# A change to a kernel

A Trainium2 kernel in raw Bass. Each change is traced through the code before it is run; then its result is given, and at the end why.

## The inputs

From the reference program:

~~~python
D_MODEL = 1024
BATCH = 1
SEQ = 512
DEPTH = 4
CTX_LEN = 256
GRID_W = 64
N_MIXERS = 3
WIDTH = D_MODEL
POOL_WINDOWS = (2, 4, 8, 16)
N_POOL_GROUPS = 4
POOL_GROUP = WIDTH // N_POOL_GROUPS
HEAD_DIM = 64
N_HEADS = WIDTH // HEAD_DIM
WIN_ROWS_MAX = 8
WIN_COLS = 16
CONV_WIDTH = 3
EPS = 1e-6
N_POOL_LAYERS = (DEPTH + 2) // 3
N_NA_LAYERS = (DEPTH + 1) // 3
N_CONV_LAYERS = DEPTH // 3
DEPTH_2 = 2
AXIS_DIM = HEAD_DIM // 2
ATTN_WIDTH = D_MODEL // 2
N_Q_HEADS = ATTN_WIDTH // HEAD_DIM
N_KV_HEADS = N_Q_HEADS // 4
KV_WIDTH = N_KV_HEADS * HEAD_DIM
FOURIER_WIDTH = D_MODEL // 4
FOURIER_GROUP = 64
N_FOURIER_GROUPS = FOURIER_WIDTH // FOURIER_GROUP
GMLP_WIDTH = D_MODEL // 4
GMLP_HEAD = 64
N_GMLP_HEADS = GMLP_WIDTH // GMLP_HEAD
CHUNK = 128
Q_BLOCK = 128
MIX_WIDTH = ATTN_WIDTH + FOURIER_WIDTH + GMLP_WIDTH
IN_WIDTH = ATTN_WIDTH + 2 * KV_WIDTH + FOURIER_WIDTH + 2 * GMLP_WIDTH
D_FF = 4 * D_MODEL
ROPE_THETA = 10000.0
_drawn_inputs = setup_inputs
def setup_inputs(seed=0):
    out = dict(first_inputs(seed))
    for name, value in second_inputs(seed + 1).items():
        if name != "x":
            out[name + "_2"] = value
    return out
def setup_inputs(seed=0):
    import zlib
    import numpy as np
    out = dict(_drawn_inputs(seed))
    spreads = {}
    factors = {'ctx': 2.821,
     'norm_g': 4.098,
     'ada_b': 3.607,
     'na_rpb': 8.0,
     'conv_db': 8.0,
     'final_g': 2.781,
     'ctx_2': 5.621,
     'norm1_g_2': 8.0,
     'norm2_g_2': 4.55,
     'q_norm_g_2': 8.0,
     'k_norm_g_2': 8.0,
     'gmlp_v_g_2': 8.0,
     'b_spatial_2': 8.0}
    for name, (base, spread) in spreads.items():
        noise = np.random.default_rng([zlib.crc32(name.encode()), seed]).standard_normal(out[name].shape)
        drawn = base * np.exp(spread * noise) if base else spread * noise
        out[name] = __import__('jax').numpy.asarray(drawn.astype(out[name].dtype))
    for name, factor in factors.items():
        out[name] = (out[name] * factor).astype(out[name].dtype)
    return out
~~~

## The kernel

This version passes the check below. Parts that the changes do not touch are left out, as marked.

~~~python
from contextlib import ExitStack
import numpy as np
from concourse import mybir
P = 128
D = 1024
KT = D // P
TX, TC = 512, 256
TT = TX + TC
NT = TT // P
EPS = 1e-6
F32 = mybir.dt.float32
F32R = mybir.dt.float32r
ALU = mybir.AluOpType
ACT = mybir.ActivationFunctionType
AX = mybir.AxisListType
GRID_W, ROWS, WIN = 64, 8, 16
# ... lines 17 to 21 left out
UW = TX + TC + 4 * PADL
WINDOWS = (2, 4, 8, 16)
MASKED = -1e30
NA_CHUNKS = ((4, 5, 0, 1), (4, 5, 0, 1, 2), (4, 5, 2, 3, 1), (4, 5, 2, 3))
NA_PLACE = ((0, 1, 4, 5), (0, 1, 2, 4, 5), (4, 5, 1, 2, 3), (4, 5, 2, 3))
NA_BIAS_W = 5 * P
# ... lines 28 to 32 left out
CTX_SECT = {0, 1, 2, 3, 4} | set(range(12, 18)) | {18, 19}
class Step:
    def __init__(self, kind, T=None, m=None, src=None, ev=None, part=None, pair=None, grp=None, layer=None, sect=None,
                 nxT=0, k=None, g=None, c=None, x0=None, what=None, half=None, qt=None, st=None, eb=None, nk=None,
                 first=False, na=False, col=None, tile=None, q0=None, n0=None, nn=None, in_end=None, has_turn=False, late=False,
                 after=()):
        self.kind, self.T, self.m, self.src, self.ev, self.part, self.pair = kind, T, m, src, ev, part, pair
        self.grp, self.layer, self.sect, self.nxT, self.k, self.g, self.c = grp, layer, sect, nxT, k, g, c
        self.x0, self.what, self.half, self.qt, self.st, self.eb, self.nk = x0, what, half, qt, st, eb, nk
        self.first, self.na, self.col, self.tile, self.q0, self.n0, self.nn = first, na, col, tile, q0, n0, nn
        self.in_end, self.has_turn, self.after, self.late = in_end, has_turn, list(after), late
        self.turn, self.w, self.ada = None, None, []
        self.pt, self.reader, self.scores, self.trans, self.of, self.in_turn = 0, self, None, None, None, False
        self.partner, self.joined, self.back, self.fill = None, False, None, 0
# ... lines 47 to 49 left out
        self.tok, self.twin, self.split, self.prepares, self.rounds = None, None, None, None, None
# ... lines 51 to 53 left out
        self.both, self.twice = False, False
        self.behind = None
        self.rest_at, self.rests = None, []
        self.aside = False
def parts_of(s):
    if s.tok is not None:
        return [(int(s.tok[0] >= TX), *s.tok)]
    return [(0, 0, TX)] if s.T == TX else [(0, 0, TX), (1, TX, TC)]
HALVES = {TX: ((0, TC), (TC, TC)), TT: ((0, TX), (TX, TC))}
def scale_at(lo):
    return TX if lo == TC else lo
# ... lines 65 to 71 stand in the diff
    return "dve"
def plan():
    steps = []
    ada_queue = [(s, k) for s in range(N_SECT) for k in range(KT)]
    results = []
    def add(kind, **a):
        s = Step(kind, **a)
        s.i = len(steps)
        steps.append(s)
        return s
# ... lines 82 to 96 left out
    def half_unit(src, ev, T, part, m=0, **a):
        return add("unit" if part else "upart", src=src, ev=ev, T=T, m=m, part=part, has_turn=True, **a)
    def full(src, ev, T, m=0, after=(), chunks=1, **a):
        s = add("unit", src=src, ev=ev, T=T, m=m, part=None, has_turn=True, **a)
        s.after = list(after)
# ... lines 102 to 112 left out
    def first_norm(T, sect):
        st = add("nstat", T=T, g=0, sect=sect)
        back = add("back", T=T)
        st.after, back.after = [steps[st.i - 1]], [st]
        st.inline = back.inline = True
# ... lines 118 to 121 left out
        tiles = [add("ntile", T=T, k=k, g=0, sect=sect) for k in range(KT)]
        back.reader, tiles[0].back = tiles[-1], back
        add("cond_rows", k=0)
        return tiles
    def updated_norm(src, T, after, sect_u, g, sect, late=False):
# ... lines 127 to 129 left out
        def part(m, tok):
# ... lines 131 to 150 left out
                tiles[tok].append(add("ntile", T=T, k=k, g=g, sect=sect))
# ... lines 152 to 161 left out
        st = stat(a)
        st.rounds = st.prepares = at[KT - 3, b]
        back = spread(a, st)
# ... lines 165 to 176 left out
        back.inline = st_b.inline = back_b.inline = True
        return (a, tiles[a]), (b, tiles[b]), {3: [st_b], 6: [back_b]}
    def norm(T, g, sect):
# ... lines 180 to 182 left out
        back = add("back", T=T, g=g)
        tiles = [add("ntile", T=T, k=k, g=g, sect=sect) for k in range(KT)]
        back.reader, tiles[0].back = tiles[-1], back
# ... lines 186 to 208 left out
        for half in range(2):
# ... lines 210 to 226 left out
    sc, tr, pv, soft = {}, {}, {}, {}
    def na_scores(n, q, k):
        sc[n] = add("scores", na=True, pair=n // 8, half=n % 8 // 4, qt=n % 4, st=0, eb=n % 2, n0=n, nk=len(NA_CHUNKS[n % 4]))
        sc[n].after = [q, k]
    def na_trans(n):
        tr[n] = add("trans", na=True, eb=n % 2, col=n % 2 * P, nk=len(NA_CHUNKS[n % 4]), qt=n % 4)
        tr[n].after = [soft[n - 1]]
    def na_soft(n):
        soft[n] = add("soft", na=True)
        soft[n].scores, soft[n].trans = sc.get(n + 1), tr.get(n)
# ... lines 237 to 239 left out
    def na_pv(n):
        mm = add("pvmm", nk=NT, has_turn=True, na=True, qt=n % 4)
        mm.after = [soft[n + 1], vt]
        return mm
    def na_pv_out(n, mm):
        pv[n] = mm.reader = add("pv", na=True, pair=n // 8, tile=n // 8, half=n % 8 // 4, q0=n % 4 * P)
        pv[n].of = mm
# ... lines 247 to 250 left out
    vt = add("vtrans")
    vt.after = [made["v"]]
    early = []
    for n in range(n_steps):
# ... lines 255 to 257 left out
        if n + 1 < n_steps:
            src = cur if i == 7 else made
            na_scores(n + 1, src["q"], src["k"])
        if n % 2 == 0 and n:
            mm = na_pv(n - 2)
# ... lines 263 to 270 left out
        if i == 0 and t:
            vt = add("vtrans")
# ... lines 273 to 304 left out
    for L in range(2):
        both = L == 0
        T = TT if both else TX
        sect = SECT0[4 + L]
# ... lines 309 to 311 left out
        todo, rp = None, None
        def head_steps(u):
# ... lines 314 to 316 left out
            back = add("back", T=t)
# ... lines 318 to 328 left out
        if both:
            final = add("final", T=TX)
# ... lines 331 to 338 left out
        todo = sk
        for e, m, t in [("v", 0, TT)] + [("sq", m, T) for m in range(1, 4)] + [(e, m, T) for e in ("sf", "su", "sgv") for m in range(2)]:
            inside = []
            if e == "sq" and m == 1:
                vt = add("vtrans")
# ... lines 344 to 353 left out
            todo = sq if e == "v" else u if e in ("sq", "sgv") else None
# ... lines 355 to 361 left out
        def four1():
            if four:
                m, n0 = four.pop(0)
# ... lines 365 to 367 left out
        hn.after = [last_in]
# ... lines 369 to 372 left out
        def spgate(m):
# ... lines 374 to 376 left out
        back = add("back", T=T)
        four1()
        back.reader = hn_of["sgv", 1] = add("gnorm", T=T, m=1, layer=L)
        back.reader.back = back
# ... lines 381 to 387 left out
        todo = []
        for m in range(4):
            for half in range(2):
                for qt in range(4):
                    todo.append((m, half, qt, NT))
        n_full = len(todo)
        for m in range(4 if both else 0):
            for half in range(2):
# ... lines 396 to 426 stand in the diff
        for n in range(len(todo)):
            s_scores(n + 2)
            if n <= n_full:
                values = n - 4 if n % 2 == 0 and n >= 4 else None
            else:
# ... lines 432 to 444 stand in the diff
            s_pv_out(n, mm)
        ready = [pv_of[0], pv_of[1], pv_of[2], pv_of[3], mix[0], mix[1], gsp[0], gsp[1]]
        split = updated_norm("H", T, ready, sect + 2, 6 + L, sect + 3, late=True)
        for c in range(4):
            hid = [full("H", "mlp", T, m) for m in range(KT)]
# ... lines 450 to 459 left out
    turn, w = 0, 0
# ... lines 461 to 498 left out
        s.a1, s.d1 = a, d
    return steps, w, results
def build_blocks(nc, A, out):
    steps, n_units, results = plan()
    with ExitStack() as ctx:
        at = [DMA_SCRATCH + 128]
        def sb(name, shape, dt=F32, offset=None):
            size = int(np.prod(shape[1:])) * 4
            if offset is None:
                offset = at[0]
                at[0] += (size + 31) // 32 * 32
            return nc.alloc_sbuf_tensor_at(name, list(shape), dt, offset=offset)
# ... lines 511 to 513 left out
        BIAS = [sb(f"bias{n}", [P, NA_BIAS_W], F32, xc_at + n * NA_BIAS_W * 4) for n in range(3)]
        h_at = at[0]
        Hh, Hl = sb("h_hi", [P, KT, TT], F32R), sb("h_lo", [P, KT, TT], F32R)
# ... lines 517 to 521 left out
        CROW = sb("cond_rows", [P, 2, D])
# ... lines 523 to 527 left out
        T1, T2, T3, T4 = T
        IDN, ONES, BONES, PERM = (sb(n, [P, P]) for n in ("ident", "ones", "head_ones", "rope_swap"))
        CS = sb("dft64", [P, 2 * P])
        MOD = sb("modulation", [P, N_SECT, 2, KT])
        ADAB = sb("ada_bias", [P, N_SECT, KT])
        NG = sb("norm_gains", [P, 9, KT])
        CV, CVT, SC = sb("cond", [P, 4, KT]), sb("cond_tanh", [P, 4, KT]), sb("cond_silu", [P, 4, KT])
        PSC = sb("pool_scale", [P, 2, KT])
        CW = sb("conv_cols", [P, 4, KT])
# ... lines 537 to 543 stand in the diff
        def arena(name, shape, dt, off):
            return sb(name, shape, dt, ar + off)
        K1 = 1024
        Dh, Dl = arena("d_hi", [P, KT, TT], F32R, 0), arena("d_lo", [P, KT, TT], F32R, 24 * K1)
        G, U = arena("gate", [P, KT, TT], F32, 48 * K1), arena("u_padded", [P, UW], F32, 72 * K1)
        Oh, Ol = arena("o_hi", [P, KT, TX], F32R, 0), arena("o_lo", [P, KT, TX], F32R, 16 * K1)
        PTh, PTl = [arena("pt_hi0", [P, NT, 256], F32R, 32 * K1)], [arena("pt_lo0", [P, NT, 256], F32R, 38 * K1)]
# ... lines 551 to 563 left out
        OWN = [GV[:, n, :] for n in range(2)]
        GT = [x[:, 0:TT].rearrange("p (n f) -> p n f", f=P) for x in (T1, T3)]
        AB = arena("fourier_mid", [P, NT, 2, 256], F32, 32 * K1)
        ROPC, ROPS = (sb(x, [P, TX], F32, acc_at + n * TX * 4) for n, x in enumerate(("rope_cos", "rope_sin")))
        WS, BS = arena("w_spatial", [P, 512], F32, 62 * K1), arena("b_spatial", [P, 2, P], F32, 30 * K1)
# ... lines 569 to 575 stand in the diff
        ADX = [adx_a[:, n] if n < 12 else adx_b[:, n - 12] for n in range(2 * KT)]
        PS = ctx.enter_context(nc.psum_tensor("turns", [P, 2, 1024], F32))
        SP_ = ctx.enter_context(nc.psum_tensor("scores", [P, 2, 1024], F32))
        def sem(name):
            return ctx.enter_context(nc.semaphore(name))
        raw_landed = [sem(f"raw_landed{n}") for n in range(2)]
        w_rounded, w_split = sem("w_rounded"), sem("w_split")
        ada_landed = [sem(f"ada_landed{n}") for n in range(2)]
        ada_done = sem("ada_done")
        crow_in, crow_tanh, crow_made = sem("cond_rows_in"), sem("cond_rows_tanh"), sem("cond_rows_made")
        cond_in = sem("cond_in")
        adx_in = [sem(f"ada_first_in{n}") for n in range(2 * KT)]
        turn_mm = sem("turn_mm")
        score_mm = [sem(f"score_mm{n}") for n in range(2)]
        act_done, dve_done = sem("act_done"), sem("dve_done")
        for_dve, for_act = sem("piece_for_dve"), sem("piece_for_act")
# ... lines 592 to 598 stand in the diff
        turn_of_w = {}
        for s in steps:
            if s.kind == "unit":
                turn_of_w[s.w] = s.turn
        step_of_turn = {s.turn: s for s in steps if s.has_turn and s.kind != "upart"}
        by_kind = {}
        for s in steps:
            by_kind.setdefault(s.kind, []).append(s)
        pool_scaled, rows_cleared = sem("pooled_tile_scaled"), sem("ada_rows_cleared")
# ... lines 608 to 614 stand in the diff
        four_first = [s for s in by_kind["four1"] if s.m == 0 and s.n0 == 0]
        sk_steps = [s for s in by_kind["unit"] if s.ev == "sk"]
        def segs(t):
            return [(0, TX)] if t == TX else [(0, TX), (TX, TC)]
        def halves_of(s):
# ... lines 620 to 627 left out
        def blocks(ap, q0):
            return ap.rearrange("p (r b c) -> p b r c", b=4, r=ROWS, c=WIN)[:, q0 // P:q0 // P + 2]
        def paired(ap):
            return ap.rearrange("p (b r c) -> p b r c", b=2, r=ROWS, c=WIN)
        def score_at(qt):
            local = (len(NA_CHUNKS[qt]) - 2) * P
            return (TX - local, TX - local, TX) if qt < 2 else (TX - TC, TX, TX - TC)
# ... lines 635 to 640 left out
        keys_cleared = sem("key_rows_cleared")
        block = ctx.enter_context(nc.Block())
        @block.sync
        def _(sp):
# ... lines 645 to 647 left out
            for dst, src in ((ONES, "ones"), (IDN, "ident"), (BONES, "bones"), (PERM, "perm"), (CS, "dft64"), (ADAB, "adab"),
                             (NG, "normg"), (PSC, "psc"), (CW, "cw"), (HG, "hg"), (EDGE, "edge")):
                sp.dma_start(dst[:], A[src]).then_inc(consts_in, 16)
# ... lines 651 to 661 left out
            for s in steps:
# ... lines 663 to 675 left out
                if s is na_norm_end:
                    sp.wait_ge(dve_done, s.d1)
                    for n in range(2):
                        sp.dma_start(BIAS[n][:], A["bias"][n]).then_inc(bias_in[n], 16)
                if s.kind == "scores" and s.na and s.n0 + 2 < len(na_scores):
                    n = s.n0 + 2
                    if n >= 3:
                        sp.wait_ge(dve_done, na_scores[n - 3].reader.d1)
                    sp.dma_start(BIAS[n % 3][:], A["bias"][n]).then_inc(bias_in[n % 3], 16)
                if s is first_ctx2:
                    sp.wait_ge(dve_done, na_pv_end.d1)
                    sp.dma_start(Xc[:], A["ctxT_2"].rearrange("(k p) t -> p k t", p=P)).then_inc(ctx2_in, 16)
                if s in sk_steps:
                    L = sk_steps.index(s)
                    sp.wait_ge(dve_done, s.first_tile.d1)
# ... lines 691 to 693 left out
                    sp.dma_start(WS[:], A["wsp"][L]).then_inc(sp_in, 16)
                    sp.dma_start(BS[:], A["bsp"][L]).then_inc(sp_in, 16)
                if s in four_first:
                    sp.wait_ge(turn_mm, s.in_end.turn + 1)
                    sp.dma_start(DC[:], A["dft_cos"]).then_inc(dft_in, 16)
                    sp.dma_start(DS[:], A["dft_sin"]).then_inc(dft_in, 16)
            for m, s in enumerate(results):
                sp.wait_ge(dve_done, s.d1)
# ... lines 702 to 704 left out
        def _(pool):
            for s in steps:
                if s in sk_steps:
                    pool.wait_ge(*ended(s))
                    for h, r in enumerate(HEAD_ROWS):
# ... lines 710 to 718 stand in the diff
                    ins.then_inc(ex_scaled, 1)
        @block.tensor
        def _(pe):
            def wait_steps(after):
                a = max([x.a1 for x in after if ends_in(x) == "act"], default=0)
# ... lines 724 to 726 left out
                if d:
                    pe.wait_ge(dve_done, d)
# ... lines 729 to 737 left out
            last_scores = [None, None]
            def free_scores(b, s):
                if last_scores[b] is not None:
                    wait_steps([last_scores[b].reader])
                last_scores[b] = s
            def keep_warm(n, turn=None):
                if turn is not None:
                    wait_steps([step_of_turn[turn - 2].reader])
                    dst = PS[:, turn % 2, 0:256]
                else:
                    if last_scores[1] is not None:
                        wait_steps([last_scores[1].reader])
# ... lines 750 to 759 left out
            def tile(s, k, first, last, parts=None, final=1):
# ... lines 761 to 763 left out
                col = (s.grp * 2 + k if s.ev == "poolmix" else k) * P
# ... lines 765 to 767 left out
                if last and final and s.part != 0:
                    ins.then_inc(turn_mm, final)
            def head_step(s):
# ... lines 771 to 794 left out
                elif s.kind == "rope":
                    free_scores(1, s)
                    x = OWN[0] if s.own else T1
                    pe.matmul(SP_[:, 1, 0:TX], PERM[:], x[:, 0:TX], start=True, stop=True).then_inc(score_mm[1], 1)
                elif s.kind == "vtrans":
# ... lines 800 to 802 left out
                    else:
                        pe.wait_ge(na_rest_made, s.behind + 1)
# ... lines 805 to 832 left out
            def pair_by_parts(u, v):
                for tok, tiles in u.split:
                    both = [x for x in (u, v) if tok[0] < x.T]
# ... lines 836 to 879 left out
            for s in steps:
# ... lines 881 to 885 left out
                elif s.kind == "adape":
# ... lines 887 to 889 left out
                    pe.wait_ge(dve_done, 1)
                    pe.wait_ge(rows_cleared, 1)
                    for k in range(KT):
                        run_inside(s, k)
                        for sect in range(2):
                            pe.wait_ge(adx_in[2 * k + sect], 16)
                            for half in range(2):
# ... lines 897 to 899 left out
                                if k == KT - 1 and sect:
                                    ins.then_inc(turn_mm, 1)
# ... lines 902 to 910 left out
                elif s.kind == "nstat":
                    if s.tok is None and s.g != 0:
                        keep_warm(8)
                    if s.tok is None:
                        pe.wait_ge(dve_done, s.d0)
# ... lines 916 to 919 left out
                elif s.kind == "back":
                    if s.tok is None:
                        pe.wait_ge(dve_done, s.d0)
# ... lines 923 to 933 left out
                    ins.then_inc(score_mm[0], 1)
                elif s.kind == "vtrans":
                    head_step(s)
                elif s.kind == "scores":
                    wait_steps(s.after)
# ... lines 939 to 944 stand in the diff
                    q = slice(s.qt * P, s.qt * P + P)
                    if not s.na:
                        pe.wait_ge(keys_cleared, s.layer + 1)
                        qh, ql, kh, kl = SQh[:, s.pair], SQl[:, s.pair], SKh[s.half], SKl[s.half]
                    if s.both:
# ... lines 950 to 953 left out
                        ins.then_inc(score_mm[s.st], 1)
# ... lines 955 to 965 left out
                                ins = pe.matmul(SP_[:, s.st, lo:lo + sz], x[:, q], y[:, lo:lo + sz], start=n == 0, stop=n == 2)
                    ins.then_inc(score_mm[s.st], 1)
                elif s.kind == "trans":
                    if s.na:
                        wait_steps(s.after)
# ... lines 971 to 977 stand in the diff
                    for n in range(s.nk if s.both else 0):
                        for j in range(2):
                            e = (j * s.nk + n) * P
                            ins = pe.transpose(dst[:, (n * 2 + j) * P:(n * 2 + j + 1) * P], EX[s.eb][:, e:e + P], IDN[:])
# ... lines 982 to 988 left out
                    ins.then_inc(score_mm[1] if s.na else turn_mm, 1)
# ... lines 990 to 995 left out
                elif s.kind == "pvmm":
# ... lines 997 to 999 left out
                    if s.na:
                        wide = NA_CHUNKS[s.qt + 1 if s.qt == 0 else s.qt]
# ... lines 1002 to 1010 left out
                    if not s.in_turn:
                        ins.then_inc(turn_mm, 1)
                elif s.kind == "gtrans":
# ... lines 1014 to 1017 left out
                    ins.then_inc(turn_mm, 1)
                elif s.kind == "spgate":
                    wait_steps(s.after)
                    free_turn(s)
                    pe.wait_ge(sp_in, 64 * (s.layer + 1))
# ... lines 1023 to 1025 left out
                    ins.then_inc(turn_mm, 1)
                elif s.kind == "four1":
# ... lines 1028 to 1032 left out
                    ins.then_inc(turn_mm, 1)
                elif s.kind == "four2":
# ... lines 1035 to 1038 left out
                    for at, lo, size in halves_of(s):
                        for j, tab in enumerate((DC, DS)):
                            n0, nn, cols = lo // P, size // P, size // 2 + 1
# ... lines 1042 to 1045 left out
                    ins.then_inc(turn_mm, 1)
        @block.scalar
        def _(act):
            given, taken, own = [0], [0], [0]
            def give(ins):
                given[0] += 1
                ins.then_inc(for_dve, 1)
            def take():
                taken[0] += 1
                act.wait_ge(for_act, taken[0])
            def chain(ins):
                own[0] += 1
                ins.then_inc(act_own, 1)
                act.wait_ge(act_own, own[0])
            def done(ins):
                ins.then_inc(act_done, 1)
            def load_table(f):
                chain(act.activation(SQT[:], EPSC[:], f))
            def scores_in(b, s):
                act.wait_ge(score_mm[b], s.fill)
            def round_unit(w):
                if w < n_units:
                    act.wait_ge(raw_landed[w % 2], 16 * (w // 2 + 1))
                    if w >= 3:
                        act.wait_ge(turn_mm, turn_of_w[w - 3] + 1)
                    act.activation(Wh[:, w % 3, :], RAW[:, w % 2, :], ACT.Copy).then_inc(w_rounded, 1)
            prev = None
            for s in steps + [None]:
# ... lines 1074 to 1080 left out
                if prev is not None and prev.kind == "ntile" and prev.g == 0 and prev.k == KT - 1:
                    round_unit(2)
                if prev is not None and (prev.kind == "cond_rows" or prev.swapped):
                    n = 2 if prev.swapped else 1
                    act.wait_ge(crow_in, 32 * n)
                    if prev.swapped:
                        act.wait_ge(ada_done, KT * (SECT0[4] - 2))
                    for c in range(2):
                        if c:
# ... lines 1090 to 1103 stand in the diff
                    act.wait_ge(dve_done, s.behind_pool.d1)
                elif s.d0 and not by_piece:
                    act.wait_ge(dve_done, s.d0)
                if s.a0 and not by_piece:
                    act.wait_ge(act_done, s.a0)
                b = None if s.turn is None else s.turn % 2
                ps = None if b is None else bank_of(s)
                t = s.T
                if s.turn is not None:
                    act.wait_ge(turn_mm, s.turn + 1)
# ... lines 1114 to 1126 left out
                elif s.kind == "nstat":
                    scores_in(1, s)
                    n0, n1 = parts_of(s)[0][1] // P, sum(parts_of(s)[-1][1:]) // P
# ... lines 1130 to 1140 left out
                elif s.kind == "ntile":
                    act.wait_ge(tile_scaled, nth_tile[s])
                    src = (T1, T2)[s.k % 2]
                    for c, lo, sz in parts_of(s):
                        ins = act.activation(Hh[:, s.k, lo:lo + sz], src[:, lo:lo + sz], ACT.Identity,
                                             bias=MOD[:, s.sect, c, s.k:s.k + 1], scale=1.0)
# ... lines 1147 to 1153 left out
                elif s.kind == "rope":
# ... lines 1155 to 1158 left out
                    if s.what == "sk":
                        for h, r in enumerate(HEAD_ROWS):
                            give(act.activation(SKh[h][r, 0:t], y[r, 0:t], ACT.Copy))
                    else:
                        give(act.activation(SQh[:, s.m, 0:t], y[:, 0:t], ACT.Copy))
# ... lines 1164 to 1198 stand in the diff
                        take()
                        give(act.activation(blocks(Oh[r, s.tile, :], s.q0), paired(PVT[r, :]), ACT.Copy))
                    else:
                        give(act.activation(Hh[r, s.tile, s.q0:s.q0 + 256], ps[r, TT:TT + 256], ACT.Copy))
                elif s.kind == "gtrans":
                    done(act.activation(GT[s.m][:, 0:t // P, :], ps[:, 0:t].rearrange("p (n f) -> p n f", f=P), ACT.Copy))
                elif s.kind == "gsplit":
                    take()
                    give(act.activation(Hh[:, 6 + s.m, 0:t], (T2, T4)[s.m][:, 0:t], ACT.Copy))
                elif s.kind == "four1":
                    done(act.activation(AB[:, s.n0:s.n0 + s.nn, s.m, :],
                                        ps[:, 0:s.nn * 256].rearrange("p (n f) -> p n f", f=256), ACT.Copy))
# ... lines 1211 to 1267 left out
        def _(dve):
            taken, own = [0], [0]
            chunk = [0]
            def give(ins):
                ins.then_inc(for_act, 1)
            def take():
                taken[0] += 1
                dve.wait_ge(for_dve, taken[0])
            def chain(ins):
                own[0] += 1
                ins.then_inc(dve_own, 1)
                dve.wait_ge(dve_own, own[0])
            def done(ins):
                ins.then_inc(dve_done, 1)
            def scores_in(b, s):
                dve.wait_ge(score_mm[b], s.fill)
# ... lines 1284 to 1287 left out
            def ada_chunk(sect, k):
# ... lines 1289 to 1292 left out
                both = sect in CTX_SECT
# ... lines 1294 to 1299 left out
            def cond_rows(n):
# ... lines 1301 to 1338 left out
            def rest(lo_dst, src, hi, scale=None):
                if scale is None:
                    return tt(lo_dst, src, hi.bitcast(F32), ALU.subtract)
                return stt(lo_dst, src, scale, hi.bitcast(F32), ALU.mult, ALU.subtract)
# ... lines 1343 to 1351 left out
            for s in steps:
                b = None if s.turn is None else s.turn % 2
                ps = None if b is None else bank_of(s)
                t = s.T
                if ends_in(s) == "dve":
                    if s.a0:
                        dve.wait_ge(act_done, s.a0)
                    if s.d0:
                        dve.wait_ge(dve_done, s.d0 - (s.ev == "poolmix" and s.m > 0))
                    if s.turn is not None:
                        dve.wait_ge(turn_mm, s.turn + 1)
# ... lines 1363 to 1397 left out
                elif s.kind == "nstat":
                    take()
                    lo, hi = parts_of(s)[0][1], sum(parts_of(s)[-1][1:])
                    n0, n1 = lo // P, hi // P
                    chain(dve.reciprocal(RMS[:, n0:n1], RMS[:, n0:n1]))
                    if s.g == 4:
# ... lines 1404 to 1412 left out
                        lo, hi, n0, n1 = 0, TX, NT, NT + nx
# ... lines 1414 to 1423 left out
                elif s.kind == "ntile":
# ... lines 1425 to 1430 left out
                    src = (T1, T2)[s.k % 2]
# ... lines 1432 to 1455 left out
                elif s.kind == "rope":
                    scores_in(0, s.back)
                    scores_in(1, s)
                    if s.what == "sk":
                        dve.wait_ge(sp_in, 64 * (s.layer + 1))
# ... lines 1461 to 1473 left out
                    else:
                        take()
                        ins = rest(SQl[:, s.m, 0:t], y[:, 0:t], SQh[:, s.m, 0:t])
                    done(ins)
                elif s.kind == "vtrans":
# ... lines 1479 to 1520 stand in the diff
                    q = slice(s.q0, s.q0 + 256)
                    if s.na:
                        give(stt(PVT[r, :], ps[r, TT:TT + 256], 0.5, G2[r, s.pair % 2, q], ALU.mult, ALU.mult))
                        take()
                        done(rest(blocks(Ol[r, s.tile, :], s.q0), paired(PVT[r, :]), blocks(Oh[r, s.tile, :], s.q0)))
                    else:
                        take()
                        done(rest(Hl[r, s.tile, q], ps[r, TT:TT + 256], Hh[r, s.tile, q]))
                elif s.kind == "spgate":
                    for h in range(2):
                        r, c = slice(64 * h, 64 * h + 64), s.n0 * P
                        ins = tt((T2, T4)[s.m][r, c:c + s.nn * P].rearrange("p (n f) -> p n f", f=P),
                                 ps[r, 0:s.nn * 256].rearrange("p (n j f) -> p n j f", j=2, f=P)[:, :, h, :],
                                 BS[r, s.m, :].unsqueeze(1).broadcast_to((64, s.nn, P)), ALU.add)
# ... lines 1535 to 1553 left out
                elif s.kind == "unit":
# ... lines 1555 to 1567 left out
                    elif s.ev == "poolmix":
                        z = (T1, T2)[m % 2]
                        stt(z[:, 0:t], ps[:, 0:t], PSC[:, s.layer, m:m + 1], G[:, m, 0:t], ALU.mult, ALU.mult).then_inc(pool_scaled, 1)
# ... lines 1571 to 1612 left out
                if s.kind == "ntile" and s.g == 0 and s.k == KT - 1:
# ... lines 1614 to 1620 left out
                if s.ada and s.d1:
                    dve.wait_ge(dve_done, s.d1)
# ... lines 1623 to 1630 left out
def constants():
# ... lines 1632 to 1651 left out
    tok = np.arange(TX)
# ... lines 1653 to 1661 left out
def bias_places():
    at = np.full((4, ROWS, WIN, NA_BIAS_W), NDR * NDC + 1)
    for b in range(4):
        local = sorted(c for c in NA_CHUNKS[b] if c < 4)
        at0 = 0 if b < 2 else TC
        for n, chunk in enumerate(local):
            for r in range(ROWS):
                for c in range(WIN):
                    q = b * WIN + c
                    first = min(max(q - WIN // 2, 0), GRID_W - WIN)
# ... lines 1672 to 1677 left out
def layout(i):
# ... lines 1679 to 1683 left out
    col = lambda v: np.ascontiguousarray(np.asarray(v).reshape(-1, P).T)
# ... lines 1685 to 1692 left out
        for half in range(2):
# ... lines 1694 to 1700 left out
        for part in (0, 1, 3, 2):
# ... lines 1702 to 1706 left out
        for part in (1, 2, 0, 3):
# ... lines 1708 to 1711 left out
    for L in range(2):
# ... lines 1713 to 1734 left out
    bias = [i["ada_b"][L][s * D:s * D + D] for L in range(4) for s in range(3)]
# ... lines 1736 to 1762 left out
~~~

## The check

Each version is built for the chip and then run in the instruction-level simulator with its race detector on. The run must end, and the outputs must be finite and agree with the reference within bounds. A version can fail by a data race, a semaphore race, a deadlock, NaN or inf, wrong values, a read of memory that it has not written, or a refusal by the build. The simulator fills memory that was never written with NaN and refuses most reads of bytes that still belong to an earlier tile.

## Change 1, to the kernel above

~~~diff
--- before.py
+++ after.py
@@ -65,7 +65,7 @@
 ACT_ONLY, DVE_ONLY = {"u", "v", "cg", "sk", "sq", "sf"}, {"cv", "cb"}
 HEAD_ROWS = (slice(0, 64), slice(64, 128))
 def ends_in(s):
-    if s.kind in ("upart", "early", "scores", "trans", "pvmm", "back", "cond_rows"):
+    if s.kind in ("upart", "early", "scores", "trans", "pvmm", "back", "cond_rows", "smax", "sexp", "shi", "sinv"):
         return None
     if s.kind in ("gtrans", "four1") or (s.kind == "adape" and s.sect == 0) or (s.kind == "unit" and s.ev in ACT_ONLY):
         return "act"
@@ -396,31 +396,43 @@
                 todo.append((m, half, 4, 2))
         def group(n):
             return n // 2 if n < n_full else n - n_full // 2
-        sc, tr, pv_of, soft = {}, {}, {}, {}
-        def s_soft(n):
-            soft[n] = add("soft", na=False)
-            soft[n].scores, soft[n].trans = sc.get(n + 2), tr.get(n)
-            for x in (soft[n].scores, soft[n].trans):
-                if x is not None:
-                    x.reader = soft[n]
+        sc, tr, pv_of, rests, inverted = {}, {}, {}, {}, set()
+        def s_exp(n):
+            if n in sc:
+                add("smax").scores = sc[n]
+                e = add("sexp", first=n < 3)
+                e.scores, e.trans = sc[n], tr.get(n - 3)
+        def s_inv(n):
+            if n in sc and n not in inverted:
+                add("sinv").scores = sc[n]
+                inverted.add(n)
+        def s_hi(n):
+            add("shi").trans = tr[n]
+        def s_rest(n):
+            if n in tr:
+                sc[n].reader = tr[n].reader = rests[n] = add("srest")
+                rests[n].trans = tr[n]
         def s_scores(n):
             if n < len(todo):
                 m, half, qt, nk = todo[n]
-                sc[n] = add("scores", na=False, layer=L, pair=m, half=half, qt=qt, st=n % 2, eb=n % 2, nk=nk)
+                sc[n] = add("scores", na=False, layer=L, pair=m, half=half, qt=qt, st=n % 2, eb=n % 3, nk=nk)
                 sc[n].after, sc[n].both = [qk], qt == 4
         def s_pv(n):
             mm = add("pvmm", nk=todo[n][3])
             mm.pt = group(n) % 2
-            mm.after = [soft[n + (n < n_full)], vt]
+            mm.after = [rests[n + (n < n_full)], vt]
             return mm
         def s_pv_out(n, of):
             m, half, qt, nk = todo[n]
-            pv_of[m] = of.reader = add("pv", na=False, pair=m, tile=m, half=half, q0=qt * P)
+            pv_of[m] = add("pv", na=False, pair=m, tile=m, half=half, q0=qt * P)
             pv_of[m].of = of
+            if of.kind == "pvmm":
+                of.reader = pv_of[m]
         mix = []
         for m in range(2):
             s_scores(m)
-            s_soft(m - 2)
+            s_exp(m)
+            s_inv(m)
             s = add("four2", m=m, T=T, has_turn=True)
             s.after = ab
             mix.append(s)
@@ -432,13 +444,22 @@
                 values = n - 3 if n == n_full + 1 else n - 2
             if values is not None:
                 s_pv(values).in_turn = True
-            tr[n] = add("trans", na=False, eb=n % 2, col=n % 2 * P if n < n_full else 0, nk=todo[n][3], has_turn=True, qt=todo[n][2])
+            tr[n] = add("trans", na=False, eb=n % 3, col=n % 2 * P if n < n_full else 0, nk=todo[n][3], has_turn=True, qt=todo[n][2])
             tr[n].pt, tr[n].both = group(n) % 2, n >= n_full
             tr[n].in_turn = values is not None
-            tr[n].after = [soft[n - 2]]
-            s_soft(n)
+            tr[n].scores = sc[n]
             if values is not None:
+                s_exp(n + 2)
+                s_inv(n + 1)
+                s_rest(n - 1)
                 s_pv_out(values, tr[n])
+                s_hi(n)
+            else:
+                s_rest(n - 1)
+                s_hi(n)
+                s_exp(n + 2)
+                s_inv(n + 1)
+        s_rest(len(todo) - 1)
         for n in (len(todo) - 2, len(todo) - 1) if both else (len(todo) - 4, len(todo) - 2):
             mm = s_pv(n)
             mm.has_turn = True
@@ -537,7 +558,7 @@
         HG = sb("head_gains", [P, 2, 4])
         EDGE = sb("pool_edges", [P, 4, 2, PADL])
         GA = sb("gain_cols", [P, 2, KT])
-        ST = sb("softmax_stats", [P, 2, 8])
+        ST = sb("softmax_stats", [P, 3, 8])
         EPSC, SQT = sb("eps", [P, 1]), sb("sqrt_tmp", [P, 1])
         RMS = sb("rms", [P, 2 * NT])
         ar = at[0]
@@ -569,7 +590,7 @@
         DC = sb("dft_cos", [P, 4, TX], F32, h_at)
         DS = sb("dft_sin", [P, 4, TX], F32, h_at + KT * TT * 4)
         Mh, Ml = arena("m_hi", [P, KT, TT], F32R, 0), arena("m_lo", [P, KT, TT], F32R, 24 * K1)
-        EX, PADDED = [T4, T2], [U, T3]
+        EX, PADDED = [T4, T2, T1], [U, T3]
         PVT = arena("pv_tmp", [P, 256], F32, 74 * K1)
         adx_a, adx_b = arena("ada_first_a", [P, 12, D], F32, 0), sb("ada_first_b", [P, 4, D], F32, h_at)
         AROW = arena("ada_rows", [P, 2, D], F32, 48 * K1)
@@ -592,7 +613,9 @@
         act_own, dve_own = sem("act_own"), sem("dve_own")
         consts_in, x_in = sem("consts_in"), sem("x_in")
         bias_in = [sem(f"bias_in{n}") for n in range(3)]
-        ex_scaled = sem("probabilities_scaled")
+        max_made, exp_made, sums_inverted, ex_scaled = (sem(x) for x in ("maxima_made", "exponentials_made", "sums_inverted",
+                                                                         "probabilities_scaled"))
+        pt_rounded = sem("probabilities_rounded")
         tile_scaled = sem("tile_scaled")
         na_scores_read, na_rest_made = sem("na_scores_read"), sem("na_probability_rests")
         ctx2_in, dft_in, sp_in, out_done = sem("ctx2_in"), sem("dft_in"), sem("sp_in"), sem("out_done")
@@ -608,7 +631,8 @@
         nth_pooled = {s: n + 1 for n, s in enumerate(x for x in steps if x.ev == "poolmix")}
         nth_tile = {s: n + 1 for n, s in enumerate(by_kind["ntile"])}
         na_scores = [s for s in by_kind["scores"] if s.na]
-        n_scaled = {s: n + 1 for n, s in enumerate(s for s in by_kind["soft"] if not s.na and s.scores is not None)}
+        nth_soft = {s: n + 1 for n, s in enumerate(s for s in by_kind["scores"] if not s.na)}
+        nth_pt = {s: n + 1 for n, s in enumerate(s for s in by_kind["trans"] if not s.na)}
         na_pv_end = [s for s in by_kind["pv"] if s.na][-1]
         first_ctx2 = [s for s in by_kind["sq0"] if s.x0 == TX][0]
         na_norm_end = [s for s in by_kind["ntile"] if s.g == 1][-1]
@@ -710,9 +734,9 @@
                         for x in (SKh, SKl):
                             ins = pool.memset(x[1 - h][r, :].bitcast(F32), 0.0)
                     ins.then_inc(keys_cleared, 1)
-                if s in n_scaled:
+                if s.kind == "sinv":
                     x = s.scores
-                    pool.wait_ge(dve_done, s.d1)
+                    pool.wait_ge(sums_inverted, nth_soft[x])
                     for j in range(1 + x.both):
                         ex = EX[x.eb][:, j * x.nk * P:(j + 1) * x.nk * P]
                         ins = pool.tensor_scalar(ex, ex, ST[:, x.eb, 6 + j:7 + j], None, ALU.mult)
@@ -939,6 +963,9 @@
                     if s.na and s.n0:
                         pe.wait_ge(na_scores_read, s.n0)
                         last_scores[0] = s
+                    elif last_scores[s.st] in nth_soft and last_scores[s.st].layer == s.layer:
+                        pe.wait_ge(exp_made, nth_soft[last_scores[s.st]])
+                        last_scores[s.st] = s
                     else:
                         free_scores(s.st, s)
                     r = slice(64 * s.half, 64 * s.half + 64)
@@ -971,7 +998,7 @@
                         free_scores(1, s)
                         dst = SP_[:, 1, :]
                     else:
-                        pe.wait_ge(ex_scaled, n_scaled[s.after[0]])
+                        pe.wait_ge(ex_scaled, nth_soft[s.scores])
                         if not s.in_turn:
                             free_turn(s)
                         dst = PS[:, b, :]
@@ -1090,14 +1117,14 @@
                             act.wait_ge(crow_made, 2 * n - 1)
                         act.activation(ACC[:], CROW[:, c, :], ACT.Tanh, scale=0.5).then_inc(crow_tanh, 1)
                 prev = s
-                if s is None or s.kind in ("cond_rows", "upart", "early", "adacol", "pool", "pads", "spgate", "scores", "trans", "pvmm", "back", "final", "gnorm", "gain") or (s.kind == "adape" and s.sect):
+                if s is None or s.kind in ("cond_rows", "upart", "early", "adacol", "pool", "pads", "spgate", "scores", "trans", "pvmm", "back", "final", "gnorm", "gain", "smax", "sinv", "srest") or (s.kind == "adape" and s.sect):
                     continue
                 if s.kind == "unit" and (s.ev in DVE_ONLY or s.ev == "xupd"):
                     continue
                 if KT - 1 in (s.k if s.kind == "sq0" and s.x0 == 0 else None,
                               s.m if s.kind == "xsum" and parts_of(s)[0][1] == 0 else None):
                     load_table(ACT.Sqrt)
-                by_piece = s.behind is not None or s.ev == "poolmix" or s.kind == "ntile" or s.kind == "nstat" and s.tok is not None or s.kind == "soft" and not s.na and s.trans is not None
+                by_piece = s.behind is not None or s.ev == "poolmix" or s.kind == "ntile" or s.kind == "nstat" and s.tok is not None or s.kind in ("sexp", "shi") and not s.first or s.kind == "pv" and not s.na
                 if s.temps is not None:
                     act.wait_ge(dve_done, s.temps.d1)
                 elif s.behind_pool is not None:
@@ -1164,35 +1191,35 @@
                 elif s.kind == "vtrans":
                     scores_in(1, s)
                     give(act.activation(Vh[:], SP_[:, 1, 0:TT].rearrange("p (n f) -> p n f", f=P), ACT.Copy))
+                elif s.kind == "sexp":
+                    x = s.scores
+                    st, ex, nk = ST[:, x.eb, :], EX[x.eb], x.nk * P
+                    if s.trans is not None:
+                        act.wait_ge(turn_mm, s.trans.turn + 1)
+                    act.wait_ge(max_made, nth_soft[x])
+                    for j in range(1 + x.both):
+                        part = slice(j * nk, j * nk + nk)
+                        ins = act.activation(ex[:, part], SP_[:, x.st, part], ACT.Exp, bias=st[:, 2 + j:3 + j], scale=1.0,
+                                             accum_out=st[:, 4 + j:5 + j])
+                    ins.then_inc(exp_made, 1)
+                elif s.kind == "shi":
+                    x = s.trans
+                    act.wait_ge(turn_mm, x.turn + 1)
+                    wide = P * (1 + x.both)
+                    act.activation(PTh[x.pt][:, 0:x.nk, x.col:x.col + wide],
+                                   PS[:, x.turn % 2, 0:x.nk * wide].rearrange("p (n q) -> p n q", q=wide), ACT.Copy).then_inc(pt_rounded, 1)
                 elif s.kind == "soft":
                     x = s.trans
                     if x is not None:
-                        if s.na:
-                            scores_in(1, x)
-                            src = SP_[:, 1, 0:x.nk * P]
-                        else:
-                            act.wait_ge(turn_mm, x.turn + 1)
-                            src = PS[:, x.turn % 2, 0:x.nk * P * (1 + x.both)]
-                        wide = P * (1 + x.both)
-                        give(act.activation(PTh[x.pt][:, 0:x.nk, x.col:x.col + wide], src.rearrange("p (n q) -> p n q", q=wide),
-                                            ACT.Copy))
+                        scores_in(1, x)
+                        give(act.activation(PTh[x.pt][:, 0:x.nk, x.col:x.col + P],
+                                            SP_[:, 1, 0:x.nk * P].rearrange("p (n q) -> p n q", q=P), ACT.Copy))
                     x = s.scores
                     if x is not None:
                         st, ex, nk = ST[:, x.eb, :], EX[x.eb], x.nk * P
                         scores_in(x.st, x)
-                        if s.na:
-                            act.wait_ge(na_scores_read, x.n0 + 1)
-                        else:
-                            take()
-                        if s.na:
-                            give(act.activation(ex[:, 0:nk], ex[:, 0:nk], ACT.Exp, bias=st[:, 2:3], scale=-1.0,
-                                                accum_out=st[:, 3:4]))
-                        else:
-                            for j in range(1 + x.both):
-                                part = slice(j * nk, j * nk + nk)
-                                ins = act.activation(ex[:, part], SP_[:, x.st, part], ACT.Exp, bias=st[:, 2 + j:3 + j], scale=1.0,
-                                                     accum_out=st[:, 4 + j:5 + j])
-                            give(ins)
+                        act.wait_ge(na_scores_read, x.n0 + 1)
+                        give(act.activation(ex[:, 0:nk], ex[:, 0:nk], ACT.Exp, bias=st[:, 2:3], scale=-1.0, accum_out=st[:, 3:4]))
                 elif s.kind == "pv":
                     r = slice(64 * s.half, 64 * s.half + 64)
                     if s.na:
@@ -1479,42 +1506,47 @@
                     scores_in(1, s)
                     take()
                     done(rest(Vl[:], SP_[:, 1, 0:TT].rearrange("p (n f) -> p n f", f=P), Vh[:]))
+                elif s.kind == "smax":
+                    x = s.scores
+                    nk, w = x.nk * P, 1 + x.both
+                    scores_in(x.st, x)
+                    src = SP_[:, x.st, 0:nk * w].rearrange("p (j k) -> p j k", k=nk) if x.both else SP_[:, x.st, 0:nk]
+                    dve.tensor_reduce(ST[:, x.eb, 2:2 + w], src, AX.X, ALU.max, negate=True).then_inc(max_made, 1)
+                elif s.kind == "sinv":
+                    x = s.scores
+                    w = 1 + x.both
+                    dve.wait_ge(exp_made, nth_soft[x])
+                    dve.reciprocal(ST[:, x.eb, 6:6 + w], ST[:, x.eb, 4:4 + w]).then_inc(sums_inverted, 1)
+                elif s.kind == "srest":
+                    y = s.trans
+                    dve.wait_ge(turn_mm, y.turn + 1)
+                    dve.wait_ge(pt_rounded, nth_pt[y])
+                    wide = P * (1 + y.both)
+                    done(rest(PTl[y.pt][:, 0:y.nk, y.col:y.col + wide],
+                              PS[:, y.turn % 2, 0:y.nk * wide].rearrange("p (n q) -> p n q", q=wide),
+                              PTh[y.pt][:, 0:y.nk, y.col:y.col + wide]))
                 elif s.kind == "soft":
                     x = s.scores
                     if x is not None:
                         st, ex, nk = ST[:, x.eb, :], EX[x.eb], x.nk * P
-                        scores_in(x.st, x)
-                        if s.na:
-                            dve.wait_ge(bias_in[x.n0 % 3], 16 * (x.n0 // 3 + 1))
-                            s0 = score_at(x.qt)[0]
-                            bias = BIAS[x.n0 % 3][:, 0:nk]
-                            dve.tensor_tensor_reduce(ex[:, 0:nk], SP_[:, 0, s0:s0 + nk], bias, -1.0, 3.0e38, ALU.add, ALU.min,
-                                                     st[:, 2:3]).then_inc(na_scores_read, 1)
-                        else:
-                            w = 1 + x.both
-                            src = SP_[:, x.st, 0:nk * w].rearrange("p (j k) -> p j k", k=nk) if x.both else SP_[:, x.st, 0:nk]
-                            give(dve.tensor_reduce(st[:, 2:2 + w], src, AX.X, ALU.max, negate=True))
+                        scores_in(0, x)
+                        dve.wait_ge(bias_in[x.n0 % 3], 16 * (x.n0 // 3 + 1))
+                        s0 = score_at(x.qt)[0]
+                        bias = BIAS[x.n0 % 3][:, 0:nk]
+                        dve.tensor_tensor_reduce(ex[:, 0:nk], SP_[:, 0, s0:s0 + nk], bias, -1.0, 3.0e38, ALU.add, ALU.min,
+                                                 st[:, 2:3]).then_inc(na_scores_read, 1)
                     y = s.trans
                     if y is not None:
-                        if s.na:
-                            scores_in(1, y)
-                            src = SP_[:, 1, 0:y.nk * P]
-                        else:
-                            dve.wait_ge(turn_mm, y.turn + 1)
-                            src = PS[:, y.turn % 2, 0:y.nk * P * (1 + y.both)]
+                        scores_in(1, y)
                         take()
-                        wide = P * (1 + y.both)
-                        ins = rest(PTl[y.pt][:, 0:y.nk, y.col:y.col + wide], src.rearrange("p (n q) -> p n q", q=wide),
-                                   PTh[y.pt][:, 0:y.nk, y.col:y.col + wide])
-                        if s.na and x is not None:
+                        ins = rest(PTl[y.pt][:, 0:y.nk, y.col:y.col + P], SP_[:, 1, 0:y.nk * P].rearrange("p (n q) -> p n q", q=P),
+                                   PTh[y.pt][:, 0:y.nk, y.col:y.col + P])
+                        if x is not None:
                             ins.then_inc(na_rest_made, 1)
                     if x is not None:
                         take()
-                        w = 1 + x.both
-                        ins = dve.reciprocal(st[:, 6:6 + w], st[:, 3:4] if x.na else st[:, 4:4 + w])
-                        if s.na:
-                            chain(ins)
-                            ins = dve.tensor_scalar(ex[:, 0:nk], ex[:, 0:nk], st[:, 6:7], None, ALU.mult)
+                        chain(dve.reciprocal(st[:, 6:7], st[:, 3:4]))
+                        ins = dve.tensor_scalar(ex[:, 0:nk], ex[:, 0:nk], st[:, 6:7], None, ALU.mult)
                     done(ins)
                 elif s.kind == "pv":
                     r = slice(64 * s.half, 64 * s.half + 64)
~~~

### Trace

1. Hunks in order.
- `ends_in` gives None for smax, sexp, shi and sinv. srest falls through to "dve".
- `plan()` replaces the dense `soft` by smax/sexp/sinv/shi/srest. `eb` becomes n%3, and the readers of scores and trans change.
- ST grows from [P,2,8] to [P,3,8], and EX gains T1.
- New semaphores are max_made, exp_made, sums_inverted and pt_rounded. New maps are nth_soft and nth_pt.
- Pool scales on sinv after sums_inverted. PE scores wait exp_made, and PE trans waits ex_scaled.
- ACT's skip list and `by_piece` change. ACT gains sexp and shi, DVE gains smax, sinv and srest, and `soft` is left for na only.

2. Step order in a layer. Before the loop come scores0, smax0, sexp0, sinv0, four2(0), then the same for 1. Iteration 0 has scores2, trans0, shi0, smax2, sexp2; `s_inv(1)` is skipped by `inverted`. Iteration 1 has scores3, trans1, srest0, shi1, smax3, sexp3, sinv2. Iteration 4 has scores6, pvmm(0), trans4, smax6, sexp6, sinv5, srest3, pv(0), shi4. After the last trip, `s_rest(len(todo) - 1)` closes the rests. So sinv comes once per scores and in scores order, in both layers; `nth_soft` numbers agree with the increments of max_made, exp_made, sums_inverted and ex_scaled.

3. Can it deadlock? In iteration 4, scores6 waits exp_made for scores4, whose sexp stands in iteration 2. pvmm(0) waits rests[1], from iteration 2. trans4 waits ex_scaled for 4, whose sinv stands in iteration 3, and its turn's predecessor is trans2, whose reader is srest2 of iteration 3. On DVE, smax6 needs scores6; sinv5 needs sexp5 (iteration 3); srest3 needs shi3 (iteration 3). On ACT, sexp6 needs trans3 and max6. Every wait points backwards in plan order.

4. The tail with both streams: n_full = 32. At n=33 values = 30 and waits rests[31], made in iteration 32. At n=34 values = 32 and waits rests[32], made in iteration 33. The final pvmm of len-2 and len-1 need rests already in the dictionary. With 32 steps the final ones are 28 and 30, needing rests[29] and rests[31]. No missing key.

5. EX slots. sexp(n) overwrites EX[n%3]. The earlier accessors are Pool's scaling and PE's transpose of n-3. `act.wait_ge(turn_mm, s.trans.turn + 1)` with `tr.get(n - 3)` covers PE, and that trans waited ex_scaled, which covers Pool. For n<3 trans is None and `first` keeps the d0 and a0 waits. T1 is new: GT[0] lives there until spgate, and any four2 temporary is older in the plan. sexp2 waits dve_done for the preceding steps. The later norm writes T1 after the last srest on DVE, which waited the last transpose. T1 is thus free for the interval shown; lines 381 to 387, which place spgate and gsplit, are left out.

6. ST slots. smax(n) writes columns 2:4 of slot n%3; the bias reader was sexp(n-3). scores(n) waited exp_made of n-2, later on ACT's strict FIFO, so that read is over. The accumulators 4:6 were read by sinv(n-3), before ex_scaled(n-3), before trans(n-3). Columns 6:8 were read by Pool before trans(n-3), and sinv(n) follows exp_made(n). The same-engine DVE read-after-write warned of in the Trainium skill's VectorE page does not arise, since ACT stands between smax and sinv. `x.eb` reaches 2, inside the new size.

7. Scores banks. SP_[:, st] is overwritten by scores(n+2) after exp_made(n); the max reader was finished because sexp waited max_made. At the layer's start `layer ==` fails, or the last user is no scores step, so free_scores is used with a real reader. Scores readers are now srest, which has a d1.

8. PT buffers. shi(n) writes PTh[group%2]. At n=4, group 2, the old content is group 0, read by pvmm(0), which precedes trans4 on PE; the turn_mm wait covers it. At 33, group 17 replaces 15, and pvmm(30) is ahead of trans33. At 34, group 18 replaces 16, and pvmm(32) is ahead. PT[0] overlaps `AB` at 32 KiB; four2 reads it on PE before trans0. srest waits both turn_mm and pt_rounded, and pvmm waits srest, so both PTh and PTl are ready.

9. Turn banks. A trans with an in-turn value has two DVE readers, pv(values) and srest(n). The reader is now srest(n), issued after pv on DVE with `done` in order and a d0 wait, so reuse also waits for pv. shi is covered by pt_rounded, and ACT's pv copy by DVE's `take()`. For a stand-alone pvmm the reader is still pv.

10. pv is now by piece on ACT. It writes Hh tiles 0 to 3, over DC. PE finished four2 before this turn, and the turn wait remains. give in ACT pv and take in DVE pv stay paired; all dense soft gives and takes were removed on both sides.

11. Do ACT and DVE read one bank together? PS has 1024 fp32 per turn. A transpose of six chunks covers columns 0 to 767, and the value lies in 768 to 1023, so both use the turn's second bank. After ACT's pv copy gives, DVE reads `ps[r, TT:TT+256]`, while ACT's shi starts on columns 512 to 767 with only a turn_mm wait. Nothing orders these two reads. The Trainium skill's PSUM page says read against read on the same bank and quadrant collides on silicon. Both accesses only read, so no data order is violated; whether the check's detector counts such a pair is not shown by any printed line. The former code held ACT's pv on dve_done, which serialised this pair. This stays open as the main hazard.

12. Operand rules. Pool touches only SBUF (EX, ST). tensor_reduce reads PSUM as its single input; srest takes one PSUM and one SBUF input. ST adds 32 bytes per partition; the total cannot be formed from the printed lines. Plan lines 461 to 498, which assign turns, are left out.

13. Weighing. Slots, counts and waits all close on every trip, with no write left unordered. The riskiest new storage access is sexp into T1, closed by the trans(n-3) turn wait and by `first`. The residual risk is the read/read pair of step 11, which would be reported as a bank conflict. The forecast is a pass, with that reservation.

Verdict before the run: it passes the check (chance of passing: 70 in 100).

### Result

The version failed with a data race.

~~~text
PsumBankConflict: PSUM bank conflict (core 0): DVE READ(turns) and the earlier Activation READ(turns) both use PSUM bank 3, partitions 0-31, and nothing orders them: the earlier instruction is Activation instruction #705 and engine DVE is only synchronized with Activation instructions through #704.
Prior Instruction I-19155 : ACT Activation wait:S[turn_mm]>=216 out=[dt.float32r@pt_hi0_92_set:[[1536, 128], [256, 6], [1, 128]]] in=[dt.float32@turns_set+1024:[[2048, 128], [1, 768]], 0, 1, 0] func=ActivationFunctionType.Copy  update:S[probabilities_rounded]++1
Current Instruction I-24691 : DVE TensorTensor wait:S[piece_for_dve]>=400 out=[dt.float32r@h_lo_55_set:[[6144, 64], [1, 256]]] in=[dt.float32@turns_set+1792:[[2048, 64], [1, 256]], dt.float32@h_hi_54_set:[[6144, 64], [1, 256]]] op=AluOpType.subtract  update:S[dve_done]++1
~~~

## Trying a fix

Step 11 already found it. The Activation READ, I-19155, is `shi`'s `[[1, 768]]` copy; the DVE READ, I-24691, is `pv` at `turns_set+1792`, element 768 of that turn. Its `piece_for_dve` wait covers only #704. A repair can make DVE's in-turn `pv` also await `shi`'s `pt_rounded`, #705.

~~~diff
--- before.py
+++ after.py
@@ -1558,4 +1558,6 @@
                     else:
                         take()
+                        if s.of in nth_pt:
+                            dve.wait_ge(pt_rounded, nth_pt[s.of])
                         done(rest(Hl[r, s.tile, q], ps[r, TT:TT + 256], Hh[r, s.tile, q]))
                 elif s.kind == "spgate":
~~~

ACT's `pv` and `shi` run in order, and DVE's `pv` now follows both, with `srest(n)` later still on DVE. `shi(n)` waits only for its turn, so the new wait closes no cycle; `sexp(n+2)` before it needs only an earlier `smax`. A stand-alone `pvmm` is absent from `nth_pt` and skips the wait. No count or space changes. The stopped run leaves later turns, both layers and `T1` as `EX[2]` unproved, which is the remaining risk. Chance of passing: 80 in 100.

The patched version passed the check.

The run confirms that DVE's `pv` waiting for `shi` removes the reported conflict and that nothing it hid fails the check; the patched version was not run on a chip. The patch cures the fault. It gives up the overlap of that read with `shi`, also where `both` copies fill columns 0 to 511, another bank than the value's. "needs only an earlier `smax`" is false: `sexp` also has `act.wait_ge(turn_mm, s.trans.turn + 1)`.

## Why change 1 failed

The deciding rule is in the Trainium skill's PSUM page: two engines on one bank and quadrant at the same time collide, reads against reads included, and on a chip such reads raise PSUM_COLLISION and mostly return wrong data (not run); here nothing orders the two reads. Before the change, `s_soft(n)` stood before `s_pv_out`. ACT's probability copy gave a piece that DVE's soft took, and DVE's pv followed it. The change puts `shi(n)` after `pv`, and DVE first awaits its `pt_rounded` in `srest(n)`, after its own `pv` read.

The trace in hindsight. Step 11 found the exact pair and then discounted it: "Both accesses only read, so no data order is violated". The skill page it cited counts reads against reads, and the run reported the pair as a data race. Step 13's "Slots, counts and waits all close on every trip" therefore did not hold.

Step 11 also misnames the earlier protection. The `dve_done` wait on ACT's pv protected another pair: ACT's pv copy against soft's rest, as far as can be told with the lines that set `d0` left out.

Step 9 treated only reuse of the turn by PE and not the two readers against each other. In step 10, DC is 4 × 512 × 4 = 8192 bytes per partition, while an Hh tile is 3072, so DC lies under tiles 0, 1 and part of 2, not all of 0 to 3.

To carry over. When a change moves or splits PSUM accesses, list each engine's reads and writes by bank and require that semaphores, directly or through other ordered instructions, order every pair on different engines that shares a bank and quadrant, even for disjoint columns that are only read.
